# A change to a kernel

A Trainium2 kernel in Tile for eight cores. Each change is traced through the code before it is run; then its result is given, and at the end why.

## The inputs

From the reference program:

~~~python
D_MODEL = 1024
BATCH = 1
SEQ = 1024
DEPTH = 1
DEC_BATCH = 1
DEC_SEQ = 512
PAST_LEN = 128
PLE_DIM = 256
ATTN_WIDTH = D_MODEL // 2
LRU_WIDTH = D_MODEL - ATTN_WIDTH
N_HEADS = 8
HEAD_V = ATTN_WIDTH // N_HEADS
HEAD_QK = HEAD_V // 2
ATTN_SCALE = HEAD_QK ** -0.5
Q_BLOCK = 128
N_BUCKETS = 32
MAX_DIST = 128
LRU_BLOCKS = 8
LRU_BW = LRU_WIDTH // LRU_BLOCKS
LRU_C = 8.0
CONV_W = 4
CONV_LEFT = 2
IN_COLS = 4 * ATTN_WIDTH + 2 * LRU_WIDTH
EPS = 1e-6
kernel_name = "hybrid_diffattn_rglru_encoder"
_drawn_inputs = setup_float32
def setup_float32(seed: int = 0) -> dict:
    key = jax.random.key(0)
    ks = jax.random.split(key, 32)
    f32 = jnp.float32
    nrm = lambda k, s, sc: jax.random.normal(k, s, f32) * sc
    a0 = jax.random.uniform(ks[20], (DEPTH, 2, LRU_WIDTH), f32, 0.9, 0.999)
    s0 = a0 ** (1.0 / LRU_C)
    lru_lambda = jnp.log(s0) - jnp.log1p(-s0)
    return {
        "x_prompt": nrm(ks[0], (BATCH, SEQ, D_MODEL), 1.0),
        "x_sample": nrm(ks[1], (DEC_BATCH, DEC_SEQ, D_MODEL), 1.0),
        "p_prompt": nrm(ks[2], (DEPTH, BATCH, SEQ, PLE_DIM), 1.0),
        "p_sample": nrm(ks[3], (DEPTH, DEC_BATCH, DEC_SEQ, PLE_DIM), 1.0),
        "g_norm": 1.0 + nrm(ks[4], (DEPTH, D_MODEL), 0.02),
        "w_in": nrm(ks[5], (DEPTH, D_MODEL, IN_COLS), D_MODEL ** -0.5),
        "q_norm": 1.0 + nrm(ks[6], (DEPTH, HEAD_QK), 0.02),
        "k_norm": 1.0 + nrm(ks[7], (DEPTH, HEAD_QK), 0.02),
        "lam_q1": nrm(ks[8], (DEPTH, HEAD_QK), 0.1),
        "lam_k1": nrm(ks[9], (DEPTH, HEAD_QK), 0.1),
        "lam_q2": nrm(ks[10], (DEPTH, HEAD_QK), 0.1),
        "lam_k2": nrm(ks[11], (DEPTH, HEAD_QK), 0.1),
        "sub_norm": 1.0 + nrm(ks[12], (DEPTH, HEAD_V), 0.02),
        "rel_bias": nrm(ks[13], (N_BUCKETS, N_HEADS), 0.5),
        "conv_w": nrm(ks[14], (DEPTH, CONV_W, LRU_WIDTH), CONV_W ** -0.5),
        "conv_b": nrm(ks[15], (DEPTH, LRU_WIDTH), 0.01),
        "w_a": nrm(ks[16], (DEPTH, 2, LRU_BLOCKS, LRU_BW, LRU_BW), LRU_BW ** -0.5),
        "b_a": nrm(ks[17], (DEPTH, 2, LRU_WIDTH), 0.1),
        "w_x": nrm(ks[18], (DEPTH, 2, LRU_BLOCKS, LRU_BW, LRU_BW), LRU_BW ** -0.5),
        "b_x": nrm(ks[19], (DEPTH, 2, LRU_WIDTH), 0.1),
        "lru_lambda": lru_lambda,
        "w_out": nrm(ks[21], (DEPTH, ATTN_WIDTH + LRU_WIDTH, D_MODEL), (ATTN_WIDTH + LRU_WIDTH) ** -0.5),
        "w_ple": nrm(ks[22], (DEPTH, PLE_DIM, D_MODEL), PLE_DIM ** -0.5),
        "w_pg": nrm(ks[23], (DEPTH, D_MODEL, D_MODEL), D_MODEL ** -0.5),
        "g_ple": 1.0 + nrm(ks[24], (DEPTH, D_MODEL), 0.02),
    }
def setup_float32(seed=0):
    import zlib
    import numpy as np
    out = dict(_drawn_inputs(seed))
    spreads = {}
    factors = {'g_norm': 4.446,
     'q_norm': 8.0,
     'k_norm': 8.0,
     'lam_q1': 5.955,
     'lam_k1': 8.0,
     'lam_q2': 2.747,
     'lam_k2': 4.581,
     'sub_norm': 31.708,
     'b_a': 7.87,
     'b_x': 6.099,
     'g_ple': 34.016,
     'conv_b': 5.393}
    for name, (base, spread) in spreads.items():
        noise = np.random.default_rng([zlib.crc32(name.encode()), seed]).standard_normal(out[name].shape)
        drawn = base * np.exp(spread * noise) if base else spread * noise
        out[name] = __import__('jax').numpy.asarray(drawn.astype(out[name].dtype))
    for name, factor in factors.items():
        out[name] = (out[name] * factor).astype(out[name].dtype)
    return out
def setup_inputs():
    return {k: jnp.asarray(v).astype(jnp.bfloat16) for k, v in setup_float32(0).items()}
~~~

## The kernel

This version passes the check below.

~~~python
import numpy as np
import concourse.tile as tile
import concourse.bass as bass
from concourse import mybir
from concourse.libnrt import get_dma_mask_from_physical, logical_to_physical_core_id
from concourse.replica_groups import CoreAddress
F32 = mybir.dt.float32
BF = mybir.dt.bfloat16
F16 = mybir.dt.float16
F32R = mybir.dt.float32r
AF = mybir.ActivationFunctionType
ALU = mybir.AluOpType
AX = mybir.AxisListType
A8 = ("core_a", "core_b", "hbm")
EPS = 1e-6
LAM_INIT = 0.2
_HALF = [(0, 0, 0), (1, 1, 1), (2, 2, 2), (3, 3, 3), (4, 4, 4), (5, 5, 5), (6, 6, 6), (7, 7, 7),
         (8, 8, 11), (9, 12, 15), (10, 16, 22), (11, 23, 31), (12, 32, 45), (13, 46, 63), (14, 64, 90),
         (15, 91, 1024)]
ORDER = (
    "wqk gA2 gB2 hA2 hB2 gi2 gA0 rp2 sq2 R2 hA0 w24@P bk2 ri2 gB0 gi0 hB0 sq0 rp0 R0 nq2 kc2@D gA1 bk0 ri0 pa pd@P "
    "pb lg200 tt200 ex20 gB1 gi1 nq0 pc kc0@P hA1 hB1 sq1 rp1 R1 lg210 lg220 tt210 tt220 bk1 rt20 pA1 ri1 ex21 nq1 "
    "dg20@P pA2 pB1 xv1 ex22 rt21 dg21@A pB2 xv2 vt1 v11@A lg230 tt230 wt20 wc20@A vt2 v12@A lg100 cv2 yy2 pp pq@A "
    "kc1@P lg101 tt100 tt101 wt21 wc21@A lg110 ep1 eq1@A ep2 lg111 lg120 tt110 tt111 ex23 pA0 ex10 eq2@D rt22 "
    "dg22@A lg121 pB0 es2 xv0 gt2 w46@P ga2 rt10 dg10@P ep0 eq0@D ex11 tt120 qA2 qB2 cv1 yy1 gg2 th2 sg2 tt121 "
    "lg130 tt130 rt23 dg23@D cv0 yy0 gt1 ga1 gx1 vt0 lg131 tt131 wt22 wt23 ex12 pv20 pv21 gt0 ga0 gx0 rt11 dg11@D "
    "wc22@D v10@D pv22 wc23@D lg000 tt000 pv23 eo2 e22 e32 lg001 tt001 wt10 wt11 wc10@D wc11@D qA1 qB1 lg010 lg011 "
    "ex13 e42 at2 rt13 es1 gg1 dg13@D lg020 la qA0 qB0 tt010 mx2 rt12 dg12@P ex00 tt011 ex01 gg0 lb1 gx2 lm1@P pv10 "
    "pv11 wt12 wc12@A wt13 wc13@A th1 lb0 tt020 lm0@P rt00 dg00@P lg021 lg030 sc1 lo2 tt021 ex02 th0 pv12 pv13 eo1 "
    "rt01 dg01@P lx2 | sd2 sg1 lg031 wt00 wc00@A tt030 tt031 ex03 wt01 wc01@A rt02 dg02@D wt02 e21 fi2 fh2 fb2@A "
    "sc0 e31 e41 at1 rt03 dg03@D mx1 lo1 lx1 sd1 wt03 ft2 fc2@D pv00 pv01 fg2 wc02@D pv02 es0 wc03@A pv03 lo0 eo0 "
    "e20 sg0 lx0 fs2 fe2 fi1 fh1 e30 e40 at0 mx0 sd0 fq2 fu2@D fp2 fv2 fb1@A ft1 fc1@D fg1 fr2 fo2 st2 fs1 fe1 fq1 "
    "fi0 fh0 fb0@A ft0 fc0@D fp1 fv1 fr1 fu1@P fo1 st1 fg0 fs0 fe0 fq0 fp0 fu0@P fv0 fr0 fo0 st0 "
)
def input_shard_spec():
    return {
        "rel_bias": (None, A8),
        "conv_w": (None, None, A8),
        "conv_b": (None, A8),
        "w_a": (None, None, A8, None, None),
        "w_x": (None, None, A8, None, None),
        "b_a": (None, None, A8),
        "b_x": (None, None, A8),
        "lru_lambda": (None, None, A8),
    }
def _onehot():
    oh = np.zeros((32, 512), np.float16)
    for b, lo, hi in _HALF:
        for n in range(lo, min(hi, 256) + 1):
            if n <= 255:
                oh[b, 255 - n] = 1
            if n > 0:
                oh[16 + b, 255 + n] = 1
    return oh
def _consts():
    eye = np.eye(128, dtype=np.float16)
    sel = np.zeros((128, 256), np.float16)
    sel[15, 0:128] = 1
    sel[31, 128:256] = 1
    fw = np.zeros((128, 128), np.float16)
    bw = np.zeros((128, 128), np.float16)
    for p in range(64):
        fw[p, 64 + p] = bw[64 + p, 64 + p] = 1
    c16 = np.concatenate([eye, sel, fw, bw], 1)
    c32 = np.zeros((128, 260), np.float32)
    for p in range(128):
        c32[p, p % 64] = c32[p, 64 + p % 64] = 1
        c32[p, 128 + 32 * (p // 32):128 + 32 * (p // 32) + 32] = 1
    c32[:, 256] = [-32 ** -0.5 if (p // 32) % 2 == 0 else 1.0 for p in range(128)]
    c32[:, 257] = -0.5
    c32[:, 258] = EPS
    c32[:, 259] = EPS * EPS
    return c16, c32
def _rev(hi, n):
    lo = hi - n
    return slice(hi, lo if lo >= 0 else None, -1)
def kernel(tc, ins, outs):
    nc = tc.nc
    c16n, c32n = _consts()
    d16 = nc.inline_tensor(c16n, name="c16const")
    d32 = nc.inline_tensor(c32n, name="c32const")
    doh = nc.inline_tensor(_onehot(), name="ohconst")
    pid_s = nc.sync.partition_id()
    ET = mybir.EngineType
    with (
        tc.manual_schedule(engines={ET.Activation, ET.PE, ET.DVE, ET.Pool}),
        tc.sbuf_pool(name="cst", bufs=1) as cst,
        tc.sbuf_pool(name="wk", bufs=2) as wk,
        tc.psum_pool(name="big", bufs=3) as big,
        tc.psum_pool(name="sml", bufs=2) as sml,
        tc.tile_pool(name="dr", bufs=1, space=bass.MemoryType.DRAM) as dr,
    ):
        def tmp(name, dt=F32):
            return wk.tile([128, 512], dt, name=name, tag="f", bufs=5)
        def bank(name, shape=(128, 512), dt=F32):
            return sml.tile(list(shape), dt, name=name, tag="s")
        SEQ = {0: (0, 0), 1: (0, 512), 2: (1, 0)}
        xsrc = [ins["x_prompt"][0, 0:512, :], ins["x_prompt"][0, 512:1024, :], ins["x_sample"][0]]
        xT = [wk.tile([128, 8, 512], BF, name="xT", tag="m8", bufs=3) for _ in range(3)]
        wl = wk.tile([128, 8, 6, 64], BF, name="wl", tag="tr", bufs=1)
        wsrc = ins["w_in"][0].rearrange("(k p) (g c) -> p k g c", p=128, c=512)
        slot = {0: 0, 1: 1, 4: 2, 2: 3, 3: 4, 5: 5}
        def load_x(c):
            nc.sync.dma_start_transpose(out=xT[c][:], in_=xsrc[c])
        def load_w(g):
            nc.sync.dma_start(out=wl[:, :, slot[g], :], in_=wsrc[:, :, g, bass.ds(pid_s * 64, 64)])
        tbl = cst.tile([32, 1], BF, name="tbl")
        oh = wk.tile([32, 512], F16, name="oh", tag="ti", bufs=1)
        c32 = cst.tile([128, 260], F32, name="c32")
        c16 = cst.tile([128, 640], F16, name="c16")
        gn = cst.tile([128, 8], BF, name="gn")
        sp = cst.tile([128, 16], BF, name="sp")
        cw = cst.tile([64, 4], BF, name="cw")
        Kt = [cst.tile([96, 1024], F16, name="KtP"), cst.tile([96, 512], F16, name="KtS")]
        Qt = [cst.tile([128, 1024], F16, name="QtP"), cst.tile([128, 512], F16, name="QtS")]
        wa = cst.tile([128, 128], BF, name="wa")
        wx = cst.tile([128, 128], BF, name="wx")
        lv = cst.tile([128, 4, 32], BF, name="lv")
        XV = [cst.tile([128, 1027], BF, name="XVP"), cst.tile([128, 515], BF, name="XVS")]
        V1 = [cst.tile([128, 8, 64], BF, name="V1P"), cst.tile([128, 4, 64], BF, name="V1S")]
        ident = c16[:, 0:128]
        nhalf = c32[:, 257:258]
        epsc = c32[:, 258:259]
        eps2 = c32[:, 259:260]
        nc.vector.memset(sp[:], 0.0)
        nc.vector.memset(wa[:], 0.0)
        nc.vector.memset(wx[:], 0.0)
        for s, n in ((0, 1024), (1, 512)):
            nc.vector.memset(XV[s][:, 0:2], 0.0)
            nc.vector.memset(XV[s][:, n + 2:n + 3], 0.0)
        def col(dst, src):
            nc.gpsimd.dma_start(out=dst, in_=src)
        nc.scalar.dma_start(out=oh[:], in_=doh[:])
        nc.sync.dma_start(out=tbl[:], in_=ins["rel_bias"][:, :])
        load_x(2)
        nc.scalar.dma_start(out=c32[:], in_=d32[:])
        nc.scalar.preload_act_table_set("natural_log_exp_and_others")
        nc.gpsimd.dma_start(out=c16[:], in_=d16[:])
        nc.gpsimd.dma_start(out=gn[:], in_=ins["g_norm"][0].rearrange("(k p) -> p k", p=128))
        load_w(0)
        load_w(1)
        load_x(0)
        load_x(1)
        for g in (4, 2, 3, 5):
            load_w(g)
        for i in range(2):
            col(sp[64 * i:64 * i + 32, 0:1], ins["q_norm"].rearrange("o n -> n o"))
            col(sp[64 * i + 32:64 * i + 64, 0:1], ins["k_norm"].rearrange("o n -> n o"))
        fp = big.tile([1, 512], F32, name="fp", tag="b")
        nc.tensor.matmul(fp[:], lhsT=tbl[:], rhs=oh[:], start=True, stop=True)
        frow = cst.tile([1, 512], BF, name="frow")
        nc.scalar.mul(frow[:], fp[:], -1.0)
        fd = dr.tile([128, 512], BF, name="fd")
        nc.scalar.dma_start(out=fd[:], in_=frow[0:1, :].unsqueeze(1).to_broadcast([1, 128, 512]))
        for d in range(2):
            col(wa[64 * d:64 * d + 64, 64 * d:64 * d + 64], ins["w_a"][0, d, 0])
            col(wx[64 * d:64 * d + 64, 64 * d:64 * d + 64], ins["w_x"][0, d, 0])
        BS = cst.tile([128, 1920], BF, name="BS")
        skew = bass.AP(tensor=fd[:].tensor, offset=fd[:].offset + 127, ap=[[511, 128], [1, 384]])
        nc.gpsimd.dma_start(out=BS[:, 768:1152], in_=skew)
        for i in range(2):
            col(sp[64 * i:64 * i + 64, 4:5], ins["conv_b"].rearrange("o n -> n o"))
        col(cw[:], ins["conv_w"][0].rearrange("t n -> n t"))
        col(sp[:, 1:2], ins["b_a"][0].rearrange("d (n o) -> (d n) o", o=1))
        col(sp[:, 2:3], ins["b_x"][0].rearrange("d (n o) -> (d n) o", o=1))
        col(sp[:, 3:4], ins["lru_lambda"][0].rearrange("d (n o) -> (d n) o", o=1))
        col(sp[0:64, 5:6], ins["sub_norm"].rearrange("o n -> n o"))
        for i, n in enumerate(("lam_q1", "lam_q2", "lam_k1", "lam_k2")):
            col(lv[:, i, :], ins[n][0].partition_broadcast(128))
        wple = cst.tile([128, 2, 1024], BF, name="wple")
        nc.sync.dma_start(out=wple[:], in_=ins["w_ple"][0].rearrange("(k p) n -> p k n", p=128))
        gpl = cst.tile([128, 512], BF, name="gpl")
        for half in range(2):
            nc.sync.dma_start(out=gpl[64 * half:64 * half + 64, :],
                              in_=ins["g_ple"][0, 512 * half:512 * half + 512].partition_broadcast(64))
        pt = cst.tile([128, 256], BF, name="pt")
        pts = cst.tile([64, 256], BF, name="pts")
        xo = []
        for r in range(3):
            src = ins["x_prompt"][0] if r < 2 else ins["x_sample"][0]
            psrc = ins["p_prompt"][0, 0] if r < 2 else ins["p_sample"][0, 0]
            row = pid_s * 64 + (512 * r if r < 2 else 0)
            t = cst.tile([128, 512], BF, name=f"xo{r}")
            for half in range(2):
                nc.sync.dma_start(out=t[64 * half:64 * half + 64, :],
                                  in_=src[bass.ds(row, 64), 512 * half:512 * half + 512])
            xo.append(t)
            nc.sync.dma_start(out=pt[64 * r:64 * r + 64, :] if r < 2 else pts[:], in_=psrc[bass.ds(row, 64), :])
        wo = cst.tile([128, 8, 1024], BF, name="wo")
        nc.sync.dma_start(out=wo[0:64], in_=ins["w_out"][0, 0:512, :].rearrange("(r p) n -> p r n", p=64))
        nc.sync.dma_start(out=wo[64:128], in_=ins["w_out"][0, 512:1024, :].rearrange("(r p) n -> p r n", p=64))
        wpg = cst.tile([128, 8, 1024], BF, name="wpg")
        nc.sync.dma_start(out=wpg[:], in_=ins["w_pg"][0].rearrange("(k p) n -> p k n", p=128))
        gnf = cst.tile([128, 8], F32, name="gnf")
        nc.vector.tensor_copy(gnf[:], gn[:])
        wg = cst.tile([128, 8, 384], F16, name="wg")
        ops = {}
        def scale(e, out, in_, s):
            if e == "A":
                nc.scalar.mul(out, in_, s)
            else:
                (nc.vector if e == "D" else nc.gpsimd).tensor_scalar(out, in_, s, None, op0=ALU.mult)
        def cpy(e, out, in_):
            if e == "A":
                nc.scalar.copy(out, in_)
            else:
                (nc.vector if e == "D" else nc.gpsimd).tensor_copy(out, in_)
        def op(*key):
            return lambda fn: ops.setdefault("".join(str(k) for k in key), fn)
        @op("wqk")
        def _():
            for k in range(8):
                nc.vector.tensor_scalar(wg[:, k, 0:128].rearrange("p (c g d) -> p g c d", c=2, g=2),
                                        wl[:, k, 0:2, :].rearrange("p g (c d) -> p g c d", c=2),
                                        gnf[:, k:k + 1], None, op0=ALU.mult)
        def scale_w(e, a, b):
            for k in range(8):
                scale(e, wg[:, k, 64 * a:64 * b], wl[:, k, a:b, :].rearrange("p g c -> p (g c)"), gnf[:, k:k + 1])
        op("w24")(lambda e="D": scale_w(e, 2, 4))
        op("w46")(lambda e="D": scale_w(e, 4, 6))
        ones = cst.tile([128, 256], F32R, name="ones")
        nc.vector.tensor_scalar(ones[:, 0:128], c32[:, 0:128], 0.0, 1.0, op0=ALU.mult, op1=ALU.add)
        nc.vector.tensor_scalar(ones[:, 128:256], c32[:, 0:128], 0.0, EPS / 32, op0=ALU.mult, op1=ALU.add)
        blk = cst.tile([128, 128], F32R, name="blk")
        nc.vector.tensor_copy(blk[:], c32[:, 128:256])
        identb = cst.tile([128, 128], BF, name="identb")
        nc.vector.tensor_copy(identb[:], ident)
        pairsum = cst.tile([128, 128], F32, name="pairsum")
        nc.gpsimd.tensor_copy(pairsum[:], c32[:, 0:128])
        t2 = big.tile([128, 2], F32, name="t2", tag="b")
        for i in range(2):
            nc.tensor.matmul(t2[:, i:i + 1], lhsT=c16[0:32, 128 + 128 * i:256 + 128 * i], rhs=tbl[:], start=True, stop=True)
        tb2 = cst.tile([128, 2], F32, name="tb2")
        nc.vector.tensor_scalar(tb2[:], t2[:], -1.0, None, op0=ALU.mult)
        gain = cst.tile([128, 1], F32, name="gain")
        nc.vector.tensor_tensor(out=gain[:], in0=sp[:, 0:1], in1=c32[:, 256:257], op=ALU.mult)
        nc.scalar.copy(BS[:, 0:768], tb2[:, 0:1].to_broadcast([128, 768]))
        nc.scalar.copy(BS[:, 1152:1920], tb2[:, 1:2].to_broadcast([128, 768]))
        S = {}
        def seq_tile(k, s):
            if (k, s) not in S:
                S[k, s] = wk.tile([128, (1024, 512)[s]], F32, name=f"{k}{s}", bufs=1)
            return S[k, s]
        def qk_ops(c):
            s, off = SEQ[c]
            def gram(ts):
                if ("gr", c) not in S:
                    S["gr", c] = bank("gr", (128, 4, 128))
                for t in ts:
                    for k in range(8):
                        xs = xT[c][:, k, 128 * t:128 * t + 128]
                        nc.tensor.matmul(S["gr", c][:, t, :], lhsT=xs, rhs=xs, start=(k == 0), stop=(k == 7))
            op("gA", c)(lambda: gram((0, 1)))
            op("gB", c)(lambda: gram((2, 3)))
            @op("gi", c)
            def _():
                gi = S["gi", c] = tmp("gi", F32R)
                nc.vector.tensor_tensor(out=gi[:].rearrange("p (t x) -> p t x", t=4), in0=S["gr", c][:],
                                        in1=ident.unsqueeze(1).to_broadcast([128, 4, 128]), op=ALU.mult)
            def qk(ks):
                if ("b1", c) not in S:
                    S["b1", c] = big.tile([128, 2, 512], F32, name="b1", tag="b")
                for k in ks:
                    nc.tensor.matmul(S["b1", c][:, 0, :], lhsT=wg[:, k, 0:128], rhs=xT[c][:, k, :], start=(k == 0), stop=(k == 7))
            op("hA", c)(lambda: qk(range(4)))
            op("hB", c)(lambda: qk(range(4, 8)))
            @op("rp", c)
            def _():
                rp = S["rp", c] = bank("rp")
                nc.tensor.matmul(rp[:], lhsT=ones[:, 0:128], rhs=S["gi", c][:], start=True, stop=True)
                nc.tensor.matmul(S["b1", c][:, 1, :], lhsT=ones[:, 128:256], rhs=S["gi", c][:], start=True, stop=False)
            @op("sq", c)
            def _():
                sq = S["sq", c] = tmp("sq", F32R)
                nc.scalar.activation(sq[:], S["b1", c][:, 0, :], AF.Square)
            @op("bk", c)
            def _():
                nc.tensor.matmul(S["b1", c][:, 1, :], lhsT=blk[:], rhs=S["sq", c][:], start=False, stop=True)
            @op("R", c)
            def _():
                rt = S["R", c] = seq_tile("rms", s)[:, off:off + 512]
                nc.scalar.activation(rt, S["rp", c][:], AF.Ln, scale=1.0 / 1024, bias=epsc)
                nc.scalar.activation(rt, rt, AF.Exp, scale=-0.5)
            @op("ri", c)
            def _():
                ri = S["ri", c] = tmp("ri")
                nc.scalar.activation(ri[:], S["b1", c][:, 1, :], AF.Ln, scale=1.0 / 32, bias=eps2)
                nc.scalar.activation(ri[:], ri[:], AF.Exp, scale=-0.5)
            @op("nq", c)
            def _():
                nc.vector.scalar_tensor_tensor(out=Qt[s][:, off:off + 512], in0=S["b1", c][:, 0, :], scalar=gain[:],
                                               in1=S["ri", c][:], op0=ALU.mult, op1=ALU.mult)
            @op("kc", c)
            def _(e="D"):
                for h in (0, 64):
                    cpy(e, Kt[s][h:h + 32, off:off + 512], Qt[s][h + 32:h + 64, off:off + 512])
        SG = cst.tile([128, 1536], BF, name="SG")
        def vg_ops(c):
            s, off = SEQ[c]
            def project(name, a, ks):
                if (name, c) not in S:
                    S[name, c] = bank(name)
                for k in ks:
                    nc.tensor.matmul(S[name, c][:], lhsT=wg[:, k, a:a + 128], rhs=xT[c][:, k, :], start=(k == 0), stop=(k == 7))
            op("pA", c)(lambda: project("b2", 128, range(4)))
            op("pB", c)(lambda: project("b2", 128, range(4, 8)))
            op("qA", c)(lambda: project("b3", 256, range(4)))
            op("qB", c)(lambda: project("b3", 256, range(4, 8)))
            @op("xv", c)
            def _():
                nc.vector.tensor_tensor(out=XV[s][:, 2 + off:514 + off], in0=S["b2", c][:], in1=S["R", c], op=ALU.mult)
            @op("vt", c)
            def _():
                vp = S["vp", c] = bank("vp", (128, 4, 64), BF)
                for t in range(4):
                    nc.tensor.transpose(vp[:, t, :], XV[s][64:128, 2 + off + 128 * t:130 + off + 128 * t], identb[64:128, 64:128])
            @op("v1", c)
            def _(e="D"):
                cpy(e, V1[s][:, off // 128:off // 128 + 4, 0:64], S["vp", c][:])
            @op("gg", c)
            def _():
                gg = S["gg", c] = wk.tile([128, 512], BF, name="gg", bufs=2)
                nc.vector.tensor_tensor(out=gg[:], in0=S["b3", c][:], in1=S["R", c], op=ALU.mult)
            @op("th", c)
            def _():
                th = S["th", c] = tmp("th")
                nc.scalar.activation(th[:], S["gg", c][:], AF.Tanh, scale=0.5)
            @op("sg", c)
            def _():
                th = S["th", c]
                nc.gpsimd.tensor_scalar(th[:], th[:], 1.0, None, op0=ALU.add)
                nc.gpsimd.tensor_tensor(out=SG[:, 512 * c:512 * c + 512], in0=th[:], in1=S["gg", c][:], op=ALU.mult)
        spf = cst.tile([128, 16], F32, name="spf")
        hb = cst.tile([128, 2], F32, name="hb")
        s1 = cst.tile([128, 4], F32, name="s1")
        spc = cst.tile([128, 2], F32, name="spc")
        gsa = cst.tile([64, 1], F32, name="gsa")
        lp = cst.tile([128, 2, 32], F32, name="lp")
        le = cst.tile([128, 2], F32, name="le")
        nlam = cst.tile([128, 1], F32, name="nlam")
        cwf = cst.tile([64, 4], F32, name="cwf")
        dcw = cst.tile([64, 4, 64], BF, name="dcw")
        @op("pa")
        def _():
            nc.vector.tensor_copy(spf[:], sp[:])
            nc.vector.tensor_copy(cwf[:], cw[:])
            nc.vector.tensor_scalar(s1[:, 0:1], spf[:, 3:4], -1.0, None, op0=ALU.mult)
            nc.vector.tensor_tensor(out=s1[:, 1:2], in0=s1[:, 0:1], in1=spf[:, 3:4], op=ALU.min)
            nc.vector.tensor_tensor(out=lp[:], in0=lv[:, 0:2, :], in1=lv[:, 2:4, :], op=ALU.mult)
            nc.vector.tensor_reduce(out=le[:], in_=lp[:], op=ALU.add, axis=AX.X)
            nc.vector.tensor_scalar(hb[:], spf[:, 1:3], 0.5, None, op0=ALU.mult)
            nc.vector.tensor_scalar(gsa[:], spf[0:64, 5:6], 0.5 * (1.0 - LAM_INIT), None, op0=ALU.mult)
            nc.vector.tensor_scalar(s1[:, 0:1], s1[:, 0:1], 0.0, None, op0=ALU.max)
        @op("pd")
        def _(e="D"):
            for j in range(4):
                scale(e, dcw[:, j, :], identb[0:64, 0:64], cwf[:, j:j + 1])
        @op("pb")
        def _():
            nc.scalar.activation(s1[:, 2:3], s1[:, 1:2], AF.Exp)
            nc.scalar.activation(s1[:, 2:3], s1[:, 2:3], AF.Ln, bias=1.0)
            nc.scalar.activation(le[:], le[:], AF.Exp)
        @op("pc")
        def _():
            nc.vector.tensor_tensor(out=s1[:, 3:4], in0=s1[:, 0:1], in1=s1[:, 2:3], op=ALU.add)
            nc.vector.tensor_scalar(spc[:, 0:1], s1[:, 3:4], 2.0, None, op0=ALU.mult)
            nc.vector.tensor_scalar(spc[:, 1:2], s1[:, 3:4], -4.0, None, op0=ALU.mult)
            nc.vector.tensor_tensor(out=nlam[:], in0=le[:, 1:2], in1=le[:, 0:1], op=ALU.subtract)
            nc.vector.tensor_scalar(nlam[:], nlam[:], -LAM_INIT, None, op0=ALU.add)
        def lru_tile(k):
            if k not in S:
                tag = {"y": "y3", "tr": "tr", "ti": "ti"}[k]
                S[k] = wk.tile([128, 1536], BF if k == "y" else F32, name=k, tag=tag, bufs=1)
            return S[k]
        def gate_ops(r):
            s, t0 = SEQ[r]
            n = 1024 if s == 0 else 512
            w = slice(512 * r, 512 * r + 512)
            @op("cv", r)
            def _():
                yp = S["yp", r] = bank("yp")
                for j in range(4):
                    nc.tensor.matmul(yp[0:64, :], lhsT=dcw[:, j, :], rhs=XV[s][0:64, t0 + j:t0 + j + 512],
                                     start=(j == 0), stop=(j == 3))
                    nc.tensor.matmul(yp[64:128, :], lhsT=dcw[:, j, :], rhs=XV[s][0:64, _rev(n - 1 - t0 + j, 512)],
                                     start=(j == 0), stop=(j == 3))
            @op("yy", r)
            def _():
                nc.scalar.activation(lru_tile("y")[:, w], S["yp", r][:], AF.Identity, bias=spf[:, 4:5])
            @op("gt", r)
            def _():
                y = lru_tile("y")
                gp = S["gp", r] = big.tile([128, 2, 512], F32, name="gp", tag="b")
                nc.tensor.matmul(gp[:, 0, :], lhsT=wa[:], rhs=y[:, w], start=True, stop=True)
                nc.tensor.matmul(gp[:, 1, :], lhsT=wx[:], rhs=y[:, w], start=True, stop=True)
            @op("ga", r)
            def _():
                gp = S["gp", r]
                nc.scalar.activation(lru_tile("tr")[:, w], gp[:, 0, :], AF.Tanh, scale=0.5, bias=hb[:, 0:1])
                nc.scalar.activation(lru_tile("ti")[:, w], gp[:, 1, :], AF.Tanh, scale=0.5, bias=hb[:, 1:2])
            @op("gx", r)
            def _():
                ti, y = lru_tile("ti"), lru_tile("y")
                nc.gpsimd.tensor_scalar(ti[:, w], ti[:, w], 1.0, None, op0=ALU.add)
                nc.gpsimd.tensor_tensor(out=ti[:, w], in0=ti[:, w], in1=y[:, w], op=ALU.mult)
            @op("lo", r)
            def _():
                y = S["y"]
                o = 0 if s == 0 else 1024
                hs = S["hs", r] = bank("hs")
                nc.tensor.matmul(hs[:], lhsT=c16[:, 384:512], rhs=y[:, o + t0:o + t0 + 512], start=True, stop=False)
                nc.tensor.matmul(hs[:], lhsT=c16[:, 512:640], rhs=y[:, _rev(o + n - 1 - t0, 512)], start=False, stop=True)
            @op("lx", r)
            def _():
                nc.vector.scalar_tensor_tensor(out=mix[r][64:128, :], in0=S["hs", r][64:128, :], scalar=0.5,
                                               in1=SG[64:128, 512 * r:512 * r + 512], op0=ALU.mult, op1=ALU.mult)
        @op("la")
        def _():
            tr = lru_tile("tr")
            for s, w in ((1, slice(1024, 1536)), (0, slice(0, 1024))):
                nc.scalar.activation(seq_tile("a", s)[:], tr[:, w], AF.Exp, scale=spc[:, 1:2], bias=spc[:, 1:2])
            nc.scalar.activation(tr[:], tr[:], AF.Tanh, scale=spc[:, 0:1], bias=spc[:, 0:1])
            nc.scalar.activation(tr[:], tr[:], AF.Sqrt, scale=0.25)
            nc.scalar.preload_act_table_set("exp_and_others")
        def scan_ops(s):
            w = slice(0, 1024) if s == 0 else slice(1024, 1536)
            @op("lb", s)
            def _(e="D"):
                tr, a = S["tr"], S["a", s]
                if e == "D":
                    nc.vector.scalar_tensor_tensor(out=tr[:, w], in0=a[:], scalar=1.0, in1=tr[:, w], op0=ALU.add, op1=ALU.mult)
                else:
                    a1 = wk.tile([128, 512], F32, name="a1", tag="f", bufs=5)
                    for h in range(0, a.shape[1], 512):
                        v = slice(w.start + h, w.start + h + 512)
                        nc.gpsimd.tensor_scalar(a1[:], a[:, h:h + 512], 1.0, None, op0=ALU.add)
                        nc.gpsimd.tensor_tensor(out=tr[:, v], in0=a1[:], in1=tr[:, v], op=ALU.mult)
            @op("lm", s)
            def _(e="P"):
                (nc.vector if e == "D" else nc.gpsimd).tensor_tensor(out=S["ti"][:, w], in0=S["ti"][:, w], in1=S["tr"][:, w], op=ALU.mult)
            @op("sc", s)
            def _():
                nc.vector.tensor_tensor_scan(out=S["y"][:, w], data0=S["a", s][:], data1=S["ti"][:, w], initial=0.0,
                                             op0=ALU.mult, op1=ALU.add)
        mix = [cst.tile([128, 512], BF, name=f"mix{r}") for r in range(3)]
        pT = cst.tile([128, 2, 192], BF, name="pT")
        epre = [cst.tile([128, 512], BF, name=f"epre{r}") for r in range(3)]
        def ple_ops():
            @op("pp")
            def _():
                pp = S["pp"] = bank("pp", (128, 2, 192), BF)
                for k in range(2):
                    nc.tensor.transpose(pp[:, k, 0:128], pt[:, k * 128:(k + 1) * 128], identb[:])
                    nc.tensor.transpose(pp[:, k, 128:192], pts[:, k * 128:(k + 1) * 128], identb[0:64, 0:64])
            op("pq")(lambda e="A": cpy(e, pT[:], S["pp"][:]))
            def one(r):
                @op("ep", r)
                def _():
                    ep = S["ep", r] = bank("ep")
                    for k in range(2):
                        for half in range(2):
                            nc.tensor.matmul(ep[64 * half:64 * half + 64, :], lhsT=pT[:, k, 64 * r:64 * r + 64],
                                             rhs=wple[:, k, 512 * half:512 * half + 512], start=(k == 0), stop=(k == 1))
                op("eq", r)(lambda e="A": cpy(e, epre[r][:], S["ep", r][:]))
            for r in range(3):
                one(r)
        def att_ops(r):
            s, q0 = SEQ[r]
            nh = 2 if s == 0 else 1
            n = 512 * nh
            nk = n // 128
            sm = cst.tile([128, 2, 4], F32, name=f"sm{r}")
            mn = cst.tile([128, 2, 4, 2], F32, name=f"mn{r}")
            def one(qt):
                qa = q0 + 128 * qt
                def half(kh):
                    u0 = 896 - qa + 512 * kh
                    @op("lg", r, qt, kh)
                    def _():
                        t = S["lg", r, qt, kh] = big.tile([128, 2, 512], F32, name="lg", tag="b")
                        for c in range(2):
                            nc.tensor.matmul(t[:, c, :], lhsT=Qt[s][64 * c:64 * c + 32, qa:qa + 128],
                                             rhs=Kt[s][64 * c:64 * c + 32, 512 * kh:512 * kh + 512], start=True, stop=True)
                    @op("tt", r, qt, kh)
                    def _():
                        if kh == 0:
                            if nh == 2:
                                S["L", r, qt] = [wk.tile([128, n], F32, name="L", bufs=5)[:] for _ in range(2)]
                            else:
                                t = wk.tile([128, 2, n], F32, name="L", bufs=5)
                                S["L", r, qt] = [t[:, c, :] for c in range(2)]
                        for c in range(2):
                            nc.vector.tensor_tensor_reduce(
                                out=S["L", r, qt][c][:, 512 * kh:512 * kh + 512], in0=S["lg", r, qt, kh][:, c, :],
                                in1=BS[:, u0:u0 + 512], op0=ALU.add, op1=ALU.min, scale=1.0,
                                scalar=3.0e38 if kh == 0 else mn[:, c, qt, 0:1], accum_out=mn[:, c, qt, kh:kh + 1])
                for kh in range(nh):
                    half(kh)
                @op("ex", r, qt)
                def _():
                    P = S["P", r, qt] = wk.tile([128, 2, 1024], BF, name="P", bufs=4)
                    for c in range(2):
                        nc.scalar.activation(P[:, c, 0:n], S["L", r, qt][c], AF.Exp, scale=-1.0,
                                             bias=mn[:, c, qt, nh - 1:nh], accum_out=sm[:, c, qt:qt + 1])
                @op("rt", r, qt)
                def _():
                    ra = wk.tile([128, 1], F32, name="ra", bufs=4)
                    nc.vector.reciprocal(ra[:], sm[:, 1, qt:qt + 1])
                    nc.vector.scalar_tensor_tensor(out=ra[:], in0=ra[:], scalar=nlam[:], in1=sm[:, 0, qt:qt + 1],
                                                   op0=ALU.mult, op1=ALU.mult)
                    S["ra", r, qt] = ra
                @op("dg", r, qt)
                def _(e="D"):
                    dg = S["dg", r, qt] = wk.tile([128, 128], BF, name="dg", bufs=3)
                    scale(e, dg[:], identb[:], S["ra", r, qt][:])
                @op("wt", r, qt)
                def _():
                    t = S["wt", r, qt] = big.tile([128, 8, 128], F32, name="wt", tag="b")
                    P = S["P", r, qt]
                    for kt in range(nk):
                        nc.tensor.matmul(t[:, kt, :], lhsT=P[:, 0, 128 * kt:128 * kt + 128], rhs=identb[:],
                                         start=True, stop=False)
                        nc.tensor.matmul(t[:, kt, :], lhsT=P[:, 1, 128 * kt:128 * kt + 128], rhs=S["dg", r, qt][:],
                                         start=False, stop=True)
                @op("wc", r, qt)
                def _(e="A"):
                    W = S["W", r, qt] = wk.tile([128, 8, 128], BF, name="W", bufs=2)
                    cpy(e, W[:, 0:nk, :], S["wt", r, qt][:, 0:nk, :])
                @op("pv", r, qt)
                def _():
                    if ("pv", r) not in S:
                        S["pv", r] = bank("pv", (128, 4, 64))
                    for kt in range(nk):
                        nc.tensor.matmul(S["pv", r][:, qt, :], lhsT=S["W", r, qt][:, kt, :], rhs=V1[s][:, kt, :],
                                         start=(kt == 0), stop=(kt == nk - 1))
            for qt in range(4):
                one(qt)
            @op("es", r)
            def _():
                se = S["se", r] = wk.tile([128, 4], F32, name="se")
                nc.vector.scalar_tensor_tensor(out=se[:], in0=sm[:, 0, :], scalar=EPS, in1=sm[:, 0, :], op0=ALU.mult, op1=ALU.mult)
            @op("eo", r)
            def _():
                o2 = S["o2", r] = wk.tile([128, 4, 64], F32, name="o2", bufs=1)
                nc.scalar.activation(o2[:], S["pv", r][:], AF.Square)
            @op("e2", r)
            def _():
                sv = S["sv", r] = wk.tile([128, 4], F32, name="sv")
                nc.vector.tensor_reduce(out=sv[:], in_=S["o2", r][:], op=ALU.add, axis=AX.X)
                nc.vector.scalar_tensor_tensor(out=sv[:], in0=sv[:], scalar=1.0 / 64, in1=S["se", r][:], op0=ALU.mult, op1=ALU.add)
            @op("e3", r)
            def _():
                rv = S["rv", r] = wk.tile([128, 4], F32, name="rv")
                nc.gpsimd.tensor_tensor(out=rv[:], in0=S["sv", r][:], in1=nhalf.to_broadcast([128, 4]), op=ALU.pow)
            @op("e4", r)
            def _():
                on = S["on", r] = wk.tile([128, 4, 64], BF, name="on")
                nc.vector.tensor_tensor(out=on[:], in0=S["pv", r][:], in1=S["rv", r][:].unsqueeze(2).to_broadcast([128, 4, 64]), op=ALU.mult)
            @op("at", r)
            def _():
                at = S["at", r] = bank("at", (64, 512), BF)
                for q in range(4):
                    nc.tensor.transpose(at[:, 128 * q:128 * q + 128], S["on", r][:, q, :], identb[:])
            @op("mx", r)
            def _():
                nc.vector.scalar_tensor_tensor(out=mix[r][0:64, :], in0=S["at", r][:], scalar=gsa[:],
                                               in1=SG[0:64, 512 * r:512 * r + 512], op0=ALU.mult, op1=ALU.mult)
        mT = [cst.tile([128, 8, 64], BF, name=f"mT{r}") for r in range(3)]
        rcv = [(cst if r == 0 else dr).tile([128, 8, 512], BF, name=f"rcv{r}") for r in range(3)]
        def fin_ops(r):
            @op("sd", r)
            def _():
                inc = cc.remote_dma_broadcast_einops(mT[r][:], mix[r][:], remote_sem=cc.sems[2 * r], rearrange="R p (S a) -> S p R a")
                cc.wait_inc(cc.sems[2 * r], inc, acquire=[mT[r][:]])
            @op("fi", r)
            def _():
                hg = S["hg", r] = big.tile([128, 2, 512], F32, name="hg", tag="b")
                nc.tensor.matmul(hg[:, 0, :], lhsT=identb[:], rhs=xo[r][:], start=True, stop=False)
            @op("fh", r)
            def _():
                hg = S["hg", r]
                for rr in range(8):
                    for half in range(2):
                        nc.tensor.matmul(hg[64 * half:64 * half + 64, 0, :], lhsT=mT[r][:, rr, :],
                                         rhs=wo[:, rr, 512 * half:512 * half + 512], start=False, stop=(rr == 7))
            @op("fb", r)
            def _(e="A"):
                hb_ = S["hb", r] = wk.tile([128, 512], BF, name="hb_")
                cpy(e, hb_[:], S["hg", r][:, 0, :])
            @op("ft", r)
            def _():
                tp = S["ht", r] = bank("htp", (128, 4, 128), BF)
                for j in range(4):
                    nc.tensor.transpose(tp[:, j, :], S["hb", r][:, 128 * j:128 * j + 128], identb[:])
            @op("fc", r)
            def _(e="D"):
                hT = S["hT", r] = wk.tile([128, 4, 128], BF, name="hT")
                cpy(e, hT[:], S["ht", r][:])
            @op("fg", r)
            def _():
                for k in range(8):
                    lh = S["hT", r][:, k % 4, 64 * (k // 4):64 * (k // 4) + 64]
                    for half in range(2):
                        nc.tensor.matmul(S["hg", r][64 * half:64 * half + 64, 1, :], lhsT=lh,
                                         rhs=wpg[:, k, 512 * half:512 * half + 512], start=(k == 0), stop=(k == 7))
            @op("fs", r)
            def _():
                tg = S["tg", r] = tmp("tg")
                nc.scalar.activation(tg[:], S["hg", r][:, 1, :], AF.Tanh, scale=0.5)
            @op("fe", r)
            def _():
                e2 = S["e2", r] = tmp("e2")
                nc.vector.scalar_tensor_tensor(out=e2[:], in0=S["tg", r][:], scalar=1.0, in1=epre[r][:], op0=ALU.add, op1=ALU.mult)
            @op("fq", r)
            def _():
                es = S["es", r] = wk.tile([128, 1], F32, name="es")
                nc.scalar.activation(S["tg", r][:], S["e2", r][:], AF.Square, accum_out=es[:])
            @op("fu", r)
            def _(e="D"):
                eg = S["eg", r] = tmp("eg")
                (nc.vector if e == "D" else nc.gpsimd).tensor_tensor(out=eg[:], in0=S["e2", r][:], in1=gpl[:], op=ALU.mult)
            @op("fp", r)
            def _():
                sp2 = S["sp2", r] = bank("sp2", (128, 1))
                nc.tensor.matmul(sp2[:], lhsT=pairsum[:], rhs=S["es", r][:], start=True, stop=True)
            @op("fv", r)
            def _():
                ev = S["ev", r] = wk.tile([128, 1], F32, name="ev")
                nc.vector.tensor_scalar(ev[:], S["sp2", r][:], 1.0 / 1024, 4 * EPS, op0=ALU.mult, op1=ALU.add)
            @op("fr", r)
            def _():
                er = S["er", r] = wk.tile([128, 1], F32, name="er")
                nc.gpsimd.tensor_tensor(out=er[:], in0=S["ev", r][:], in1=nhalf, op=ALU.pow)
            @op("fo", r)
            def _():
                ob = S["ob", r] = wk.tile([128, 512], BF, name="ob", bufs=3)
                nc.vector.scalar_tensor_tensor(out=ob[:], in0=S["eg", r][:], scalar=S["er", r][:], in1=S["hg", r][:, 0, :],
                                               op0=ALU.mult, op1=ALU.add)
            @op("st", r)
            def _():
                dst = outs[0][0, 512 * r:512 * r + 512, :] if r < 2 else outs[1][0]
                dv = dst.rearrange("(R t) (h f) -> h t R f", R=8, h=2)
                for arm in tc.SwitchCoreId([ET.Pool, ET.SP]):
                    me = arm.logical % 8
                    chip = [logical_to_physical_core_id(arm.logical - me + x, arm.node_id_4, trn_type="TRN2") for x in range(8)]
                    masks = [get_dma_mask_from_physical(x, chip[0]) for x in chip]
                    to = CoreAddress.from_physical(chip[0])
                    cc.remote_dma(rcv[r][:, me, :], S["ob", r][:], remote_sem=cc.sems[2 * r + 1], pid=to.pnc,
                                  routing_id=to.rid, dma_engine_mask=masks[me])
                    if me == 0:
                        cc.wait_inc(cc.sems[2 * r + 1], sum(bin(x).count("1") for x in masks), acquire=[rcv[r][:]])
                        for half in range(2):
                            nc.sync.dma_start(out=dv[half], in_=rcv[r][64 * half:64 * half + 64, :, :])
        for c in range(3):
            qk_ops(c)
            vg_ops(c)
            gate_ops(c)
            att_ops(c)
            fin_ops(c)
        scan_ops(0)
        scan_ops(1)
        ple_ops()
        def run(name):
            name, _, e = name.partition("@")
            ops[name](*([e] if e else []))
        first, second = ORDER.split("|")
        for name in first.split():
            run(name)
        nc.gpsimd.tensor_copy(mT[0][0:64, 0, 0:1], Qt[0][0:64, 1023:1024])
        with tc.collective(replica_groups=[list(range(8))],
                           shared_outs=[t[:] for t in mT] + [t[:] for t in rcv], sems=6) as cc:
            for name in second.split():
                run(name)
~~~

## The check

Each version is built for the chip and then run in the instruction-level simulator with its race detector on. The run must end, and the outputs must be finite and agree with the reference within bounds. A version can fail by a data race, a semaphore race, a deadlock, NaN or inf, wrong values, a read of memory that it has not written, or a refusal by the build. The simulator fills memory that was never written with NaN and refuses most reads of bytes that still belong to an earlier tile. Tile gives a tile its slot at its first write; tiles of one tag take their slots in the order in which the code first writes them, while other ready work may be reordered; a deadlock over slots is found when the kernel is built.

## Change 1, to the kernel above

~~~diff
--- before.py
+++ after.py
@@ -18,19 +18,19 @@
          (8, 8, 11), (9, 12, 15), (10, 16, 22), (11, 23, 31), (12, 32, 45), (13, 46, 63), (14, 64, 90),
          (15, 91, 1024)]
 ORDER = (
-    "wqk gA2 gB2 hA2 hB2 gi2 gA0 rp2 sq2 R2 hA0 w24@P bk2 ri2 gB0 gi0 hB0 sq0 rp0 R0 nq2 kc2@D gA1 bk0 ri0 pa pd@P "
-    "pb lg200 tt200 ex20 gB1 gi1 nq0 pc kc0@P hA1 hB1 sq1 rp1 R1 lg210 lg220 tt210 tt220 bk1 rt20 pA1 ri1 ex21 nq1 "
-    "dg20@P pA2 pB1 xv1 ex22 rt21 dg21@A pB2 xv2 vt1 v11@A lg230 tt230 wt20 wc20@A vt2 v12@A lg100 cv2 yy2 pp pq@A "
-    "kc1@P lg101 tt100 tt101 wt21 wc21@A lg110 ep1 eq1@A ep2 lg111 lg120 tt110 tt111 ex23 pA0 ex10 eq2@D rt22 "
-    "dg22@A lg121 pB0 es2 xv0 gt2 w46@P ga2 rt10 dg10@P ep0 eq0@D ex11 tt120 qA2 qB2 cv1 yy1 gg2 th2 sg2 tt121 "
-    "lg130 tt130 rt23 dg23@D cv0 yy0 gt1 ga1 gx1 vt0 lg131 tt131 wt22 wt23 ex12 pv20 pv21 gt0 ga0 gx0 rt11 dg11@D "
-    "wc22@D v10@D pv22 wc23@D lg000 tt000 pv23 eo2 e22 e32 lg001 tt001 wt10 wt11 wc10@D wc11@D qA1 qB1 lg010 lg011 "
-    "ex13 e42 at2 rt13 es1 gg1 dg13@D lg020 la qA0 qB0 tt010 mx2 rt12 dg12@P ex00 tt011 ex01 gg0 lb1 gx2 lm1@P pv10 "
-    "pv11 wt12 wc12@A wt13 wc13@A th1 lb0 tt020 lm0@P rt00 dg00@P lg021 lg030 sc1 lo2 tt021 ex02 th0 pv12 pv13 eo1 "
-    "rt01 dg01@P lx2 | sd2 sg1 lg031 wt00 wc00@A tt030 tt031 ex03 wt01 wc01@A rt02 dg02@D wt02 e21 fi2 fh2 fb2@A "
-    "sc0 e31 e41 at1 rt03 dg03@D mx1 lo1 lx1 sd1 wt03 ft2 fc2@D pv00 pv01 fg2 wc02@D pv02 es0 wc03@A pv03 lo0 eo0 "
-    "e20 sg0 lx0 fs2 fe2 fi1 fh1 e30 e40 at0 mx0 sd0 fq2 fu2@D fp2 fv2 fb1@A ft1 fc1@D fg1 fr2 fo2 st2 fs1 fe1 fq1 "
-    "fi0 fh0 fb0@A ft0 fc0@D fp1 fv1 fr1 fu1@P fo1 st1 fg0 fs0 fe0 fq0 fp0 fu0@P fv0 fr0 fo0 st0 "
+    "wqk gA2 gB2 hA2 hB2 gi2 rp2 sq2 bk2 gA0 ri2 nq2 kc2@P hA0 gB0 gi0 R2 hB0 rp0 sq0 pa lg200 tt200 bk0 ri0 nq0 R0 "
+    "gA1 gB1 lg210 w24@P tt210 lg220 gi1 pb tt220 pc ex20 rt20 dg20 ex21 hA1 hB1 rp1 sq1 lg230 tt230 R1 pA1 pB1 xv1 "
+    "bk1 ri1 wt20 wc20@D nq1 kc1@D pA0 w46@P kc0@P pB0 xv0 vt1 v11@D lg100 rt21 tt100 lg101 lg110 ex22 ex23 rt22 "
+    "dg21 rt23 dg23 tt101 tt110 dg22 pp pq@A pd@P cv1 yy1 cv0 yy0 ep1 eq1@A wt21 wc21@A vt0 v10@D lg111 tt111 ex10 "
+    "ex11 qA2 qB2 gg2 th2 lg000 tt000 es2 lg001 tt001 gt1 ga1 gx1 pA2 pB2 rt11 xv2 dg11 rt10 lg120 gt0 ga0 gx0 ep2 "
+    "eq2@A cv2 yy2 lg121 tt120 tt121 wt22 ex00 vt2 v12@D ep0 eq0@D gt2 ga2 pv20 pv21 wc22@D wt23 wc23@D lg130 pv22 "
+    "dg10 ex12 pv23 eo2 lg131 tt130 tt131 wt10 wt11 wc10@D e22 e32 sg2 wc11@D rt12 dg12 qA1 qB1 rt00 gg1 lg010 "
+    "lg011 lg020 e42 qA0 qB0 ex13 tt010 tt011 gg0 tt020 rt13 lg021 tt021 es1 dg13 at2 wt12 pv10 pv11 lg030 la lb1 "
+    "gx2 lm1@P mx2 dg00 lb0 lm0@P sc1 wc12@A ex01 wt13 tt030 wt00 pv12 wc13@A pv13 th1 lo2 lx2 rt01 | sd2 eo1 e21 "
+    "e31 ex02 dg01 wc00@A lg031 tt031 ex03 rt02 e41 th0 wt01 wc01@A sg1 dg02 wt02 sc0 rt03 dg03 at1 mx1 lo1 wt03 "
+    "lx1 es0 pv00 pv01 sd1 sg0 wc02@D fi2 fh2 pv02 wc03@A pv03 eo0 e20 e30 e40 lo0 lx0 fb2@A fi1 fh1 ft2 fc2@D at0 "
+    "mx0 sd0 fb1@A ft1 fc1@D fg2 fs2 fe2 fu2@P fq2 fg1 fs1 fe1 fq1 fy0 fp2 fv2 fr2 fu1@D fo2 st2 fx0 fc0@A fi0 fgA0 "
+    "fsA0 fp1 fv1 feA0 fr1 fo1 st1 fgB0 fsB0 feB0 fu0@D fqA0 fh0 fqB0 fp0 fv0 fr0 fo0 st0 "
 )
 def input_shard_spec():
     return {
@@ -338,6 +338,7 @@
         lp = cst.tile([128, 2, 32], F32, name="lp")
         le = cst.tile([128, 2], F32, name="le")
         nlam = cst.tile([128, 1], F32, name="nlam")
+        identn = cst.tile([128, 128], F32, name="identn")
         cwf = cst.tile([64, 4], F32, name="cwf")
         dcw = cst.tile([64, 4, 64], BF, name="dcw")
         @op("pa")
@@ -367,6 +368,7 @@
             nc.vector.tensor_scalar(spc[:, 1:2], s1[:, 3:4], -4.0, None, op0=ALU.mult)
             nc.vector.tensor_tensor(out=nlam[:], in0=le[:, 1:2], in1=le[:, 0:1], op=ALU.subtract)
             nc.vector.tensor_scalar(nlam[:], nlam[:], -LAM_INIT, None, op0=ALU.add)
+            nc.vector.tensor_scalar(identn[:], ident, nlam[:], None, op0=ALU.mult)
         def lru_tile(k):
             if k not in S:
                 tag = {"y": "y3", "tr": "tr", "ti": "ti"}[k]
@@ -506,13 +508,11 @@
                 def _():
                     ra = wk.tile([128, 1], F32, name="ra", bufs=4)
                     nc.vector.reciprocal(ra[:], sm[:, 1, qt:qt + 1])
-                    nc.vector.scalar_tensor_tensor(out=ra[:], in0=ra[:], scalar=nlam[:], in1=sm[:, 0, qt:qt + 1],
-                                                   op0=ALU.mult, op1=ALU.mult)
                     S["ra", r, qt] = ra
                 @op("dg", r, qt)
-                def _(e="D"):
+                def _():
                     dg = S["dg", r, qt] = wk.tile([128, 128], BF, name="dg", bufs=3)
-                    scale(e, dg[:], identb[:], S["ra", r, qt][:])
+                    nc.vector.tensor_scalar(dg[:], identn[:], S["ra", r, qt][:], sm[:, 0, qt:qt + 1], op0=ALU.mult, op1=ALU.mult)
                 @op("wt", r, qt)
                 def _():
                     t = S["wt", r, qt] = big.tile([128, 8, 128], F32, name="wt", tag="b")
@@ -592,29 +592,53 @@
                 tp = S["ht", r] = bank("htp", (128, 4, 128), BF)
                 for j in range(4):
                     nc.tensor.transpose(tp[:, j, :], S["hb", r][:, 128 * j:128 * j + 128], identb[:])
+            @op("fy", r)
+            def _():
+                t = S["fx", r] = bank("fx", (128, 8, 64))
+                for k in range(8):
+                    h = 64 * (k // 4)
+                    nc.tensor.matmul(t[:, k, :], lhsT=xo[r][h:h + 64, 128 * (k % 4):128 * (k % 4) + 128],
+                                     rhs=identb[h:h + 64, h:h + 64], start=(k == 0), stop=False)
+            @op("fx", r)
+            def _():
+                for k in range(8):
+                    for rr in range(8):
+                        nc.tensor.matmul(S["fx", r][:, k, :], lhsT=wo[:, rr, 128 * k:128 * k + 128], rhs=mT[r][:, rr, :],
+                                         start=False, stop=(k == 7 and rr == 7))
             @op("fc", r)
             def _(e="D"):
                 hT = S["hT", r] = wk.tile([128, 4, 128], BF, name="hT")
-                cpy(e, hT[:], S["ht", r][:])
-            @op("fg", r)
-            def _():
-                for k in range(8):
-                    lh = S["hT", r][:, k % 4, 64 * (k // 4):64 * (k // 4) + 64]
-                    for half in range(2):
-                        nc.tensor.matmul(S["hg", r][64 * half:64 * half + 64, 1, :], lhsT=lh,
-                                         rhs=wpg[:, k, 512 * half:512 * half + 512], start=(k == 0), stop=(k == 7))
-            @op("fs", r)
-            def _():
-                tg = S["tg", r] = tmp("tg")
-                nc.scalar.activation(tg[:], S["hg", r][:, 1, :], AF.Tanh, scale=0.5)
-            @op("fe", r)
-            def _():
-                e2 = S["e2", r] = tmp("e2")
-                nc.vector.scalar_tensor_tensor(out=e2[:], in0=S["tg", r][:], scalar=1.0, in1=epre[r][:], op0=ALU.add, op1=ALU.mult)
-            @op("fq", r)
-            def _():
-                es = S["es", r] = wk.tile([128, 1], F32, name="es")
-                nc.scalar.activation(S["tg", r][:], S["e2", r][:], AF.Square, accum_out=es[:])
+                if r == 0:
+                    cpy(e, hT[:].rearrange("p j (h t) -> p h j t", h=2), S["fx", r][:].rearrange("p (h j) t -> p h j t", h=2))
+                else:
+                    cpy(e, hT[:], S["ht", r][:])
+            cols = [slice(0, 512)] if r else [slice(0, 256), slice(256, 512)]
+            es = wk.tile([128, 2], F32, name="es", bufs=3)
+            def gate(i, w):
+                t = "AB"[i] if r == 0 else ""
+                @op("fg" + t, r)
+                def _():
+                    for k in range(8):
+                        lh = S["hT", r][:, k % 4, 64 * (k // 4):64 * (k // 4) + 64]
+                        for half in range(2):
+                            nc.tensor.matmul(S["hg", r][64 * half:64 * half + 64, 1, w], lhsT=lh,
+                                             rhs=wpg[:, k, 512 * half + w.start:512 * half + w.stop], start=(k == 0), stop=(k == 7))
+                @op("fs" + t, r)
+                def _():
+                    if i == 0:
+                        S["tg", r] = tmp("tg")
+                    nc.scalar.activation(S["tg", r][:, w], S["hg", r][:, 1, w], AF.Tanh, scale=0.5)
+                @op("fe" + t, r)
+                def _():
+                    if i == 0:
+                        S["e2", r] = tmp("e2")
+                    nc.vector.scalar_tensor_tensor(out=S["e2", r][:, w], in0=S["tg", r][:, w], scalar=1.0, in1=epre[r][:, w],
+                                                   op0=ALU.add, op1=ALU.mult)
+                @op("fq" + t, r)
+                def _():
+                    nc.scalar.activation(S["tg", r][:, w], S["e2", r][:, w], AF.Square, accum_out=es[:, i:i + 1])
+            for i, w in enumerate(cols):
+                gate(i, w)
             @op("fu", r)
             def _(e="D"):
                 eg = S["eg", r] = tmp("eg")
@@ -622,7 +646,8 @@
             @op("fp", r)
             def _():
                 sp2 = S["sp2", r] = bank("sp2", (128, 1))
-                nc.tensor.matmul(sp2[:], lhsT=pairsum[:], rhs=S["es", r][:], start=True, stop=True)
+                for i in range(len(cols)):
+                    nc.tensor.matmul(sp2[:], lhsT=pairsum[:], rhs=es[:, i:i + 1], start=(i == 0), stop=(i == len(cols) - 1))
             @op("fv", r)
             def _():
                 ev = S["ev", r] = wk.tile([128, 1], F32, name="ev")
~~~

### Trace

1. Hunks in order.
- `ORDER` is rewritten. The issue order changes on Activation, PE, DVE and Pool, and so do the first writes of tags `b` (3 slots of two banks), `s` (2 slots of one bank), `f` (5), `L`, `P`, `W`, `dg`.
- `identn` is added, F32 [128,128], written at the end of `pc`.
- `rt` loses the product with `nlam` and `sm`. `dg` becomes a DVE `tensor_scalar` with two pointer scalars.
- `fy`/`fx` are new: one `s` bank (128,8,64) F32, filled from `xo`, `identb`, `wo`, `mT`.
- `fc` for r=0 reads `fx` instead of `ht`.
- `fg`, `fs`, `fe`, `fq` go through `gate`, split in column halves A/B for r=0. `es` becomes [128,2] with 3 buffers.
- `fp` accumulates one or two columns.

2. Does the new order deadlock over slots? It is enough that every data dependency points backwards in `ORDER` and that each reused slot's last access precedes the new first write.
- Tag `b`, first trips: fp, t2, b1_2, b1_0, lg200, lg210. lg210 takes b1_2's slot, and `nq2` is earlier. lg220 takes lg200's, and `tt200` is earlier.
- Middle: lg111 needs tt101, lg000 needs tt110, lg001 needs `wc21@A`, gt1 needs tt111. All come earlier.
- Last: fi2 needs `wc01@A`, fi1 needs `wc02@D`, fi0 needs `wc03@A`. All come earlier, and three `hg` tiles fill the three slots.

3. Tag `s`.
- gr2, rp2, gr0 (after gi2), rp0 (after R2), gr1 (after gi0), rp1 (after R0).
- Middle: pv2 follows v12 and is held to e42. b3_1 takes the other slot, and qA0 follows `e42`. at2 follows gg1, and pv10 follows gg0.
- Last: ft2 follows e40, at0 follows lx0, ft1 follows `fc2@D`, fy0 follows mx0, fp2 follows `fc1@D`, fp1 follows `fc0@A`.
No cycle over `s`.

4. Other tags.
- `f`: gi2 sq2 ri2 gi0 sq0, then ri0 after rp2. At the end eg2 is read last in `fo2`, which is earlier than feA0; tg1 is last used in `fq1`, earlier than fu0.
- `L`: tt100 takes two tiles, the second in L20's slot, after ex20. tt030's second tile takes the slot of L01's first, after `ex01`.
- `P`: ex02 is the 11th and takes ex12's slot; wt12 is before the bar.
- `W`: wc02 follows pv00.
- `dg`: dg20, dg21, dg23, dg22 (after wt20); dg10 comes after wt22 and wt23.
- `tr` takes `wl`'s single slot at ga1; w24 and w46 read `wl` earlier.
Deadlock is closed for these.

5. Is anything read before its writer? lg100 reads `Kt[0]` 0:512, written by `kc0@P` earlier; lg101 needs kc1, earlier. cv1 reverses over all of XV, and xv1 and xv0 precede it. `dcw` comes from `pd@P` before cv1. gt2 follows yy2. `la` follows ga1, ga0, ga2. lm1 follows gx2 and lb1; lo2 follows sc1. pv10 reads V1P from v11 and v10. `identn` is written in `pc`, before `rt20 dg20`. All ordered.

6. Is the new `dg` right? `identn` = ident·nlam; times `ra` = 1/sm1; times sm0. That equals the old nlam·sm0/sm1 on the diagonal. Both pointer scalars are F32, as the Trainium skill requires of two scalars in one Vector instruction. The operands are in SBUF and start at partition 0. `ra` has 4 buffers, read by `dg`; the longest run, rt21 rt22 dg21 rt23, holds three. Correct.

7. Space, since the total is near the limit. `wk`: 10240+24576+6144+6144+6144+6144+3072+2048+20480+16384+768+4096+1024+1024+2048+2048+3072 = 115456, plus about 544 of small tiles. `cst`: about 92,100 before the change, plus `identn` 512. The sum is near 208,600, against about 212,800. It fits by about 4,200 bytes.

8. `fy`/`fx` accumulation flags. Do eight regions in one bank lose sums? fy k=0 has `start=(k == 0)`, which clears the written bits of the bank on all four quadrants (M=128) and sets columns 0–63. k=1 through k=7 find clear bits and overwrite columns 64k to 64k+63. `fx` then adds with `start=False` everywhere, 8×8 matmuls. No second start touches the bank. The bits are sound.

9. `fy` values. xo partition 64·half+t, column c holds feature 512·half+c. For k=5, h=64: `xo[r][64:128, 128:256]` with `identb[64:128, 64:128]` gives features 640–767 by 64 tokens. `fc` puts fx[p,4h+j,t] at hT[p,j,64h+t], and `fg` reads `[k % 4, 64*(k // 4)...]`. The layout agrees.

10. `fy` row placement. Which array rows does each matmul use?
- k=0,1,2,3: h=0, operands on partitions 0–63, K=64, so the upper row tile.
- k=4,…,7: h=64, partitions 64–127, the lower row tile.
All write `t[:, k, :]`, k·256 bytes into the same 2 KiB bank, on partitions 0–127. So k=3 writes columns 192–255 and k=4 writes columns 256–319 of one bank, same quadrants, from different row tiles of one tiling mode.

11. Does anything order k=3 against k=4? They are consecutive PE instructions, and no semaphore joins them. Queue order remains. The Trainium skill's tensor engine page has tiles on different row groups run concurrently, starting about 4 ns apart; k=3 streams 64 columns, far longer. In-order completion therefore does not keep the writes apart. The PSUM page states that different row tiles may not access one bank at the same time, that software must synchronise them, and that such writes raise the collision error at four or more fp32 columns; here there are 64. Tile gives two TensorE instructions queue order only, which is not enough across row tiles.

12. Is there a line that separates them? `bank("fx", (128, 8, 64))` is a single tile in a single bank, and nothing stands between k=3 and k=4. By contrast `lg` uses row groups 0 and 64 but writes `t[:, c, :]`, 2 KiB apart, in two banks. `vt` uses only rows 64–127, `cv` only rows 0–63. The conflict stays open.

13. The split gate. fgA0 writes columns 0–255 of bank 1 of `hg`, fsA0 reads them, then fgB0 starts and clears that bank's bits after group A is complete and read. Same-bank accesses of two engines are serialized by Tile. Bank 0, opened by fi0 with `stop=False`, is untouched until fh0 adds. The `fq` halves write es columns 0 and 1, and `fp` sums both with start on i=0. For r>0 only column 0 is used. Closed.

14. Weighing. Slots, data order, space, `dg` and the gate split all close. One fault stands: the row-tile switch in `fy0` between k=3 and k=4 into one PSUM bank with nothing ordering the two writes. It is present on every schedule, since PE is issued in the written order. The remaining doubt is whether the detector models row-tile overlap; if it does not, the values come out right. The forecast is a PSUM bank conflict reported as a race.

Verdict before the run: it fails with a data race (chance of passing: 30 in 100).

### Result

The version failed with a data race.

~~~text
concourse.bass_interp.WorkerRaceCondition: Worker process crashed during simulation: 1 (exit code 1), 2 (exit code 1), 3 (exit code 1), 4 (exit code 1), 5 (exit code 1), 6 (exit code 1), 7 (exit code 1), 8 (exit code 1)
Worker 1 raised bass_rust.PsumBankConflict: PSUM bank conflict (core 0): PE WRITE(fx_1322) and the earlier PE WRITE(fx_1322) both use PSUM bank 7, partitions 0-31, and nothing orders them: the earlier instruction is PE instruction #1219 and engine PE is only synchronized with PE instructions through #1147. PSUM collision: two Tensor Engine matmuls from different row tiles (stationary operands at SBUF partitions 0 and 64, tiling mode 64x128) write the same PSUM bank quadrant (partitions 0-127 and 0-127) without ordering. The PE array runs different row tiles of one tiling mode concurrently; on  [cut]
Prior Instruction I-1326 :  PE Matmult out=[dt.float32@fx_1322_set+192:[[512, 128], [1, 64]]] in=[dt.bfloat16@identb_215_set:[[128, 64], [1, 64]], dt.bfloat16@xo0_190_set+384:[[512, 64], [1, 128]]] start_tensor_calc=False stop_tensor_calc=False tile_size=(64, 128) tile_position=(0, 0) ldweights=False  layer=timed_kernel
Current Instruction I-1327 :  PE Matmult out=[dt.float32@fx_1322_set+256:[[512, 128], [1, 64]]] in=[dt.bfloat16@identb_215_set+8256:[[128, 64], [1, 64]], dt.bfloat16@xo0_190_set+32768:[[512, 64], [1, 128]]] start_tensor_calc=False stop_tensor_calc=False tile_size=(64, 128) tile_position=(64, 0) ldweights=False  layer=timed_kernel
Prior Instruction Traceback:
File "kernel.py", line 698, in kernel
run(name)
File "kernel.py", line 690, in run
ops[name](*([e] if e else []))
File "kernel.py", line 600, in _
nc.tensor.matmul(t[:, k, :], lhsT=xo[r][h:h + 64, 128 * (k % 4):128 * (k % 4) + 128],
Current Instruction Trace
~~~

## Trying a fix

Steps 10 and 11 found it: I-1326 is k=3 (`fx` offset 192, position (0, 0)), I-1327 is k=4 (offset 256, position (64, 0)), both in bank 7. Contracting all 128 partitions in `fy` removes the row tiles without another bank. The message is cut after "on".

~~~diff
--- before.py
+++ after.py
@@ -598,6 +598,6 @@
                 for k in range(8):
                     h = 64 * (k // 4)
-                    nc.tensor.matmul(t[:, k, :], lhsT=xo[r][h:h + 64, 128 * (k % 4):128 * (k % 4) + 128],
-                                     rhs=identb[h:h + 64, h:h + 64], start=(k == 0), stop=False)
+                    nc.tensor.matmul(t[:, k, :], lhsT=xo[r][:, 128 * (k % 4):128 * (k % 4) + 128],
+                                     rhs=identb[:, h:h + 64], start=(k == 0), stop=False)
             @op("fx", r)
             def _():
~~~

All eight `fy` matmuls now use K=128, like those of `fx`, so no row tiles overlap. Columns h to h+63 of `identb` select the same 64 tokens; the other rows of `xo` are written, finite and multiplied by zero. Flags, 256 bytes per region, slots and space stay unchanged. The remaining risk is a fault later in the new order, such as in `fx0` or the split gate, which the first stop hid; the trace found none there. Chance of passing: 86 in 100.

The patched version passed the check.

The run confirms that the order the detector missed is no longer needed, and that the rest of the change, including `fx0` and the split gate, passes; the patched version was not run on a chip. The patch cures the fault: each `fy` matmul now takes all 128 rows, so the second row tile is gone. It gives up only the possible overlap of the two row tiles.

## Why change 1 failed

The Trainium skill's PSUM page gives the deciding rule: different row tiles of one tiling mode may not write one bank at once, and software must order them. Before the change `xo` entered PSUM through `fi`, one matmul over all 128 rows, and `ft` transposed `hb` the same way. On a chip that page measures error 1004 for such writes at four or more fp32 columns; the failing version was not run on a chip.

The trace in hindsight. The forecast of a failure was right, and for the real cause. Steps 10 to 12 decided it.

Steps 5 and 6 each hold a false sentence. Step 5 says that `cv1` reverses over all of XV; its reversed reads cover columns 0–514 and its forward reads columns 512–1026, so it still needs both `xv0` and `xv1`, and the order it found stands. Step 6 says of `ra` that "the longest run, rt21 rt22 dg21 rt23, holds three"; `dg21` has read its tile before `rt23`, so at most two wait at once there, and two is the maximum elsewhere in `ORDER`. The four buffers suffice either way. Step 6 also cites its dtype rule loosely: the rule asks that the two pointer scalars share a dtype, which they do.

Step 14's doubt whether the detector models row-tile overlap is settled: it does. The patched version, which differs from the failing one in the `fy` operands alone, also supports the closings on slots, space, `dg` and the split gate in the simulator. Step 7's `cst` total was given only as approximate.

To carry over. When a loop of matmuls with K of 64 or less moves its operands' start partition between iterations, check that the outputs of different row tiles of one tiling mode lie in different PSUM banks or quadrants, or are ordered; disjoint columns of one bank and PE queue order are not enough.
